# A change to a kernel

A Trainium2 kernel in raw Bass. Each change is traced through the code before it is run; then its result is given, and at the end why.

## The inputs

From the reference program:

~~~python
D_MODEL = 1024
BATCH = 1
SEQ = 128
DEPTH = 2
DEC_BATCH = 1
DEC_SEQ = 256
PAST_LEN = 128
GRID_W = 64
HEAD_DIM = 64
N_Q_HEADS = 8
N_KV_HEADS = 2
GROUP = N_Q_HEADS // N_KV_HEADS
ATT_W = N_Q_HEADS * HEAD_DIM
KV_W = N_KV_HEADS * HEAD_DIM
N_FREQ = HEAD_DIM // 4
ROPE_THETA = 10000.0
CONV_W = 512
POOL_W = 512
POOL_SIZES = (2, 4, 8, 16)
POOL_GROUPS = 4
POOL_GC = POOL_W // POOL_GROUPS
N_BRANCH = 4
BRANCH_W = 512
D_FF = -(-(8 * D_MODEL) // (3 * 256)) * 256
BLOCK = 128
WINDOW = 128
EPS = 1e-6
NEG = -1e30
kernel_name = "hybrid_diffusion_prefix_trunk_step"
_drawn_inputs = setup_inputs
def setup_inputs(seed: int = 0) -> dict:
    key = jax.random.key(seed)
    ks = jax.random.split(key, 32)
    n = lambda k, s, sc: jax.random.normal(k, s, jnp.float32) * sc
    n_in = 2 * ATT_W + 4 * KV_W + 3 * CONV_W + POOL_W + N_BRANCH * D_MODEL
    cshape = (DEC_BATCH, DEPTH, PAST_LEN, N_KV_HEADS, HEAD_DIM)
    return {
        'x_prompt': n(ks[0], (BATCH, SEQ, D_MODEL), 1.0),
        'x_sample': n(ks[1], (DEC_BATCH, DEC_SEQ, D_MODEL), 1.0),
        'cache_k_attn': n(ks[2], cshape, 1.0),
        'cache_v_attn': n(ks[3], cshape, 1.0),
        'cache_k_win': n(ks[4], cshape, 1.0),
        'cache_v_win': n(ks[5], cshape, 1.0),
        'c': n(ks[6], (DEC_BATCH, D_MODEL), 1.0),
        'c_ctx': n(ks[7], (D_MODEL,), 1.0),
        'w_mod': n(ks[8], (DEPTH, D_MODEL, 6 * D_MODEL), 0.5 * D_MODEL ** -0.5),
        'b_mod': n(ks[9], (DEPTH, 6 * D_MODEL), 0.01),
        'g_mix': 1.0 + n(ks[10], (DEPTH, D_MODEL), 0.02),
        'g_ffn': 1.0 + n(ks[11], (DEPTH, D_MODEL), 0.02),
        'w_in': n(ks[12], (DEPTH, D_MODEL, n_in), D_MODEL ** -0.5),
        'gq_attn': 1.0 + n(ks[13], (DEPTH, HEAD_DIM), 0.02),
        'gk_attn': 1.0 + n(ks[14], (DEPTH, HEAD_DIM), 0.02),
        'gq_win': 1.0 + n(ks[15], (DEPTH, HEAD_DIM), 0.02),
        'gk_win': 1.0 + n(ks[16], (DEPTH, HEAD_DIM), 0.02),
        'sink_win': n(ks[17], (DEPTH, N_Q_HEADS), 0.5),
        'conv_w': n(ks[18], (DEPTH, 3, CONV_W), 3 ** -0.5),
        'pool_w': n(ks[19], (DEPTH, POOL_GROUPS, POOL_GC, POOL_GC), POOL_GC ** -0.5),
        'pool_scale': 1.0 + n(ks[20], (DEPTH, POOL_W), 0.1),
        'w_branch': n(ks[21], (DEPTH, N_BRANCH, BRANCH_W, D_MODEL), BRANCH_W ** -0.5),
        'w_out': n(ks[22], (DEPTH, D_MODEL, D_MODEL), D_MODEL ** -0.5),
        'w_gate_up': n(ks[23], (DEPTH, D_MODEL, 2 * D_FF), D_MODEL ** -0.5),
        'w_down': n(ks[24], (DEPTH, D_FF, D_MODEL), D_FF ** -0.5),
    }
def setup_inputs(seed=0):
    import zlib
    import numpy as np
    out = dict(_drawn_inputs(seed))
    spreads = {}
    factors = {'cache_k_attn': 6.536,
     'cache_v_attn': 5.238,
     'cache_k_win': 5.266,
     'cache_v_win': 4.307,
     'b_mod': 3.164,
     'g_mix': 2.835,
     'g_ffn': 7.342,
     'gq_attn': 8.0,
     'gk_attn': 2.848,
     'gq_win': 8.0,
     'gk_win': 2.725,
     'sink_win': 8.0,
     'pool_scale': 2.87}
    for name, (base, spread) in spreads.items():
        noise = np.random.default_rng([zlib.crc32(name.encode()), seed]).standard_normal(out[name].shape)
        drawn = base * np.exp(spread * noise) if base else spread * noise
        out[name] = __import__('jax').numpy.asarray(drawn.astype(out[name].dtype))
    for name, factor in factors.items():
        out[name] = (out[name] * factor).astype(out[name].dtype)
    return out
~~~

## The kernel

This version passes the check below. Parts that the changes do not touch are left out, as marked.

~~~python
from contextlib import ExitStack
import numpy as np
import concourse.bass as bass
import concourse.mybir as mybir
P = 128
F32 = mybir.dt.float32
F32R = mybir.dt.float32r
ALU = mybir.AluOpType
ACT = mybir.ActivationFunctionType
AXX = mybir.AxisListType.X
DEPTH = 2
D = 1024
DC = D // P
T_LAT, T_CTX = 256, 128
T = T_LAT + T_CTX
# ... lines 16 to 37 left out
RING = 4
SLAB = 2048
LAT, CTX = slice(0, T_LAT), slice(T_LAT, T)
HALF_SWAP = [i ^ N_FREQ for i in range(32)]
V_BMOD, V_GMIX, V_GFFN, V_CONV, V_PSC, V_GAIN = 0, 48, 56, 64, 76, 80
NV = 84
NVX = NV + 4
M_SH1, M_SC1, M_G1, M_SH2, M_SC2, M_G2 = range(0, 48, 8)
# ... lines 46 to 74 left out
DOTS = 34
GATE_SLABS, GATE_DOTS = 5, 14
# ... lines 77 to 85 left out
def plan():
    units, slab_of = [], []
    def add(kind, indices, K, slab):
        slab_of.append(slab)
        for j, i in enumerate(indices):
            units.append(dict(kind=kind[j] if isinstance(kind, tuple) else kind, i=i, K=K,
                              part=j, slab=len(slab_of) - 1, shape=slab[0]))
# ... lines 93 to 122 left out
    U = len(units)
# ... lines 124 to 132 left out
    for i, at in reversed(list(enumerate((6, 7, 7, 7, 8, 9, 10, 11, 12, 13)))):
# ... lines 134 to 192 left out
        for at, what, y in ((F + 4 + 2 * x, "dot_", x), (F + 5 + 2 * x, "load_", x + 2)):
# ... lines 194 to 196 left out
        at = base["down"] + 1 + 2 * (x - 20)
# ... lines 198 to 206 left out
UNITS, SLABS, HOOKS, MID, BASE, LAST_UNIT, GATE_HOOKS = plan()
U, S = len(UNITS), len(SLABS)
# ... lines 209 to 236 left out
def columns(arrays):
    def cols(a):
        return a.reshape(DEPTH, -1, P)
    gains = [np.tile(arrays[n], (1, 2))[:, None, :] for n in ("gq_attn", "gk_attn", "gq_win", "gk_win")]
    swapped = [g[:, :, np.arange(P) ^ N_FREQ] for g in gains]
    v = np.concatenate([cols(arrays[n]) for n in ("b_mod", "g_mix", "g_ffn", "conv_w", "pool_scale")] + gains + swapped, axis=1)
# ... lines 243 to 248 left out
N_F, N_D = BASE["a"], BASE["down"]
assert U % RING == 0 and S % RING == 0
class Signal:
    def __init__(self, sem, per_layer, before=0, step=1):
        self.sem, self.per_layer, self.before, self.step = sem, per_layer, before, step
    def __call__(self, l, k):
        return self.sem, (l * self.per_layer + (k + self.before + 1)) * self.step
class Steps:
    def __init__(self, sem, sizes, name):
        self.sem, self.sizes, self.name = sem, sizes, name
# ... lines 259 to 271 left out
def program(nc, io, sizes):
    with ExitStack() as ctx:
        base = (nc.sbuf_base + 63) // 64 * 64
        top = base
        def place(name, shape, dt=F32, at=None):
            nonlocal top
            size = (2 if dt == mybir.dt.bfloat16 else 4) * int(np.prod(shape[1:]))
            size = (size + 31) // 32 * 32
            if at is None:
                at, top = top, top + size
            place.end = at + size
            return nc.alloc_sbuf_tensor_at(name, shape, dt, offset=at)
        raw = place("raw", [P, RING, SLAB])
        w_hi = place("w_hi", [P, RING, DC * P], F32R)
        w_lo = place("w_lo", [P, RING, DC * P], F32R)
# ... lines 287 to 292 stand in the diff
        br_hi = place("br_hi", [P, 16, T], F32R, at=G)
        br_lo = place("br_lo", [P, 16, T], F32R, at=G + 16 * T * 4)
        Z = G + 2 * 16 * T * 4
        merged = place("merged", [P, DC, T], at=Z)
        gate_t = place("gate_t", [P, 4, T], at=Z + DC * T * 4)
        assert place.end <= top
        Q1 = G + 8 * T * 4
        q_sq = place("q_sq", [P, 2, T], at=Q1)
        q_raw = place("q_raw", [P, 3, T], at=place.end)
        k_lo0 = place("k_lo0", [P, PAST + T], F32R, at=place.end)
        assert place.end - (PAST + T) * 4 >= Q1 + 4 * T * 4
        pw = place("pw", [P, CC, P], at=place.end)
        assert place.end <= Q1 + 8 * T * 4
        ZL = 1 + T_LAT + 1 + T_CTX + 1
        PL = 16 + T_LAT + 16 + T_CTX + 16
        pin = place("pin", [P, 2, PL], at=Z)
        ps_a = place("ps_a", [P, PL], at=place.end)
        ps_b = place("ps_b", [P, PL], at=place.end)
        cz = place("cz", [P, ZL], at=place.end)
        cy = place("cy", [P, 2, ZL - 1], at=place.end)
        cu = place("cu", [P, 2, T], at=place.end)
        cgb = place("cgb", [P, 2, T], at=place.end)
        assert place.end <= top, (place.end, top)
        nx = place("nx", [P, 4, T], at=Z)
        nf = place("nf", [P, 4, T], at=place.end)
        c_raw = place("c_raw", [2 * DC, P], at=G)
        cond_sg = place("cond_sg", [2 * DC, 2, P], at=place.end)
        start_w = place("start_w", [P, 4, SLAB], at=place.end)
        assert place.end <= Z
# ... lines 322 to 325 left out
        x_acc = place("x_acc", [P, T], at=place.end)
# ... lines 327 to 332 left out
        q_mix = place("q_mix", [P, 4, T], at=place.end)
        k_past = place("k_past", [P, 2, KVW], at=place.end)
        q_rot = place("q_rot", [P, T_LAT], at=place.end)
        k_out = place("k_out", [P, 2, KVW], at=place.end)
        assert place.end <= top
        mod_w = place("mod_w", [P, 2, SLAB], at=q_at + 3 * T * 4)
        next_row = place("next_row", [P, 2, 2 * P], at=place.end)
# ... lines 340 to 352 left out
        vec_all = place("vec_all", [P, DEPTH, NVX])
        vec = place("vec", [P, NVX])
        modc = place("modc", [P, 48, 2])
        gain = place("gain", [P, 2, DC, 2])
# ... lines 357 to 377 left out
        tr = psum("tr", [P, 2, 512])
        def signal(name, per_layer, before=0, step=1):
            return Signal(ctx.enter_context(nc.semaphore(name)), per_layer, before, step)
# ... lines 381 to 386 left out
        unit_done = signal("unit_done", U, before=RING)
        x_stat = signal("x_stat", 2)
        x_bcast = signal("x_bcast", 2)
# ... lines 390 to 402 left out
        hi_ready = signal("hi_ready", U)
        h_hi_ready = signal("h_hi_ready", 16)
# ... lines 405 to 424 left out
        ff_hi = signal("ff_hi", FC)
        cond_tanh = signal("cond_tanh", 0)
        lo_ready = signal("lo_ready", U, before=8)
        vec_ready = signal("vec_ready", 1)
# ... lines 429 to 434 stand in the diff
        k_ready = signal("k_ready", 2)
        past_split = signal("past_split", 2)
        qk_split = signal("qk_split", 10)
        v_ready = signal("v_ready", 2)
# ... lines 439 to 446 left out
        dot_both = signal("dot_both", 0, before=1)
        dot_ready = signal("dot_ready", DOTS // 2, before=1)
        cond_row_ready = signal("cond_row_ready", 0)
        gain_ready = signal("gain_ready", 5)
# ... lines 451 to 478 left out
        vals_in = signal("vals_in", 1, step=16 * 2)
# ... lines 480 to 500 left out
        def gate_dot(l, i):
            return (GATE_DOTS + DOTS) * l + i
        def own_dot(l, i):
            return gate_dot(l, GATE_DOTS) + (0 if l else OWN_FIRST) + i
        def next_dot(i):
            return GATE_DOTS + (i if i < OWN_FIRST else i + 8)
# ... lines 507 to 521 left out
        def load_mod(engine, w, l, at, done):
            rows = io["w_mod_pack"][l, at].rearrange("a p c -> p (a c)")
            for part in (slice(SLAB // 2, SLAB), slice(0, SLAB // 2)):
                engine.dma_start(w[:, part], rows[:, part]).then_inc(done, 16)
        def weights_of(n, to):
            u = UNITS[n]
            K, j, slot = u["K"], u["part"], u["slab"] % RING
# ... lines 529 to 533 left out
        def load_x(engine, s):
            part = slice(2 * s, 2 * s + 2)
            engine.dma_start(x[:, part, :].rearrange("p c t -> p (c t)"),
                             io["x_t"][:, part, :].rearrange("p c t -> p (c t)")).then_inc(x_in[s].sem, 16)
        @block.sync
        def _(sp):
            def slab(l, s, it=0, per=0):
                slot = s % RING
                layer = l % DEPTH if s < 2 and not isinstance(l, int) else l
                before, wrap = (s - RING) % S, U if s < RING else 0
                sp.wait_ge(*lo_ready(l, LAST_UNIT[before] - wrap + it * (2 * per)))
                dst, done = raw[:, slot, :], slab_in[slot].sem
# ... lines 546 to 548 left out
                for part in (slice(0, half), slice(half, 2 * half)):
                    sp.dma_start(dst[:, part], rows[:, part]).then_inc(done, 16)
# ... lines 551 to 596 left out
            for d in range(DC):
                sp.wait_ge(*x_ready(DEPTH - 1, 8 + d))
                sp.dma_start(io["y_t"][:, d, :], x[:, d, :]).then_inc(y_stored.sem, 16)
            sp.wait_ge(*kv_stored(DEPTH - 1, 0))
            sp.wait_ge(*y_stored(0, DC - 1))
        @block.tensor
        def _(pe):
            def parts(n, k):
                K = UNITS[n]["K"]
# ... lines 606 to 629 left out
            def unit(l, n, it=0, per=0):
                u = UNITS[n]
                pe.wait_ge(*lo_ready(l, n + it * per))
                first, last = u.get("first", True), u.get("last", True)
# ... lines 634 to 665 left out
            def normed_chunk(l, n, which, k):
                pe.wait_ge(*h_hi_ready(l, 8 * which + k))
# ... lines 668 to 673 left out
                pe.wait_ge(*h_ready(l, 8 * which + k))
# ... lines 675 to 679 left out
            def statistics(l, which):
                pe.wait_ge(*x_summed(l, 7 * which - 1))
                pe.wait_ge(*x_squared(l, 8 * which - 1))
                for t in range(TT):
                    part = slice(P * t, P * t + P)
# ... lines 685 to 691 left out
            def broadcast(l, which):
                pe.wait_ge(*x_rs_ready(l, which))
                for t in range(TT):
                    ins = pe.transpose(tr[:, 0, P * t:P * t + P], x_rs[:, t:t + 1].broadcast_to([P, P]), ident)
                ins.then_inc(x_bcast.sem, 1)
# ... lines 697 to 710 left out
            def hook(l, what, i, it):
# ... lines 712 to 744 left out
                elif what == "kout":
                    pe.wait_ge(*k_ready(l, i))
                    claim(0)
                    pe.transpose(tr[:, 0, 0:P], q_mix[:, i, CTX], ident).then_inc(k_turned.sem, 1)
                    reader[0] = k_out_ready(l, i)
                elif what == "cache":
                    pe.wait_ge(*past_in(l, 0))
                    claim(0)
                    pe.transpose(tr[:, 0, 0:P], k_past[:, i, :], ident).then_inc(past_turned.sem, 1)
# ... lines 754 to 813 left out
            def start_chunk(k, units=range(N_Q, N_Q + 3)):
                pe.wait_ge(*h_ready(0, k))
# ... lines 816 to 858 left out
            for l in range(DEPTH):
# ... lines 860 to 887 left out
                for k in range(DC):
                    normed_chunk(l, N_F, 1, k)
                unit(l, N_F + 3)
                with pe.Fori(0, 4) as it:
                    for n in range(N_F + 4, N_F + 12):
                        unit(l, n, it, 8)
                        after(l, n, it)
                for n in range(N_F + 36, N_D):
                    unit(l, n)
                    after(l, n)
                for n in range(N_D, U):
                    if n < N_D + 8 and n % 2 == 0:
                        pe.wait_ge(*ff_split(l, UNITS[n]["k0"] + UNITS[n]["K"] - 1))
                    unit(l, n)
                if l < DEPTH - 1:
# ... lines 903 to 910 left out
        def _(act):
# ... lines 912 to 918 left out
            def post(l, n, it=0, per=0):
# ... lines 920 to 922 left out
                if kind in ("out", "proj", "b", "gc"):
                    if kind == "b":
                        k = i + it * 4
                        act.wait_ge(*ff_prod(l, k))
                        c = bass.ds(k, 1) if per else slice(i, i + 1)
# ... lines 928 to 937 stand in the diff
                    if i >= 2:
                        act.wait_ge(*q_stat(l, i - 2))
                    act.activation(q_sq[:, i % 2, :], ps, ACT.Square)
                    if i >= 3:
# ... lines 942 to 949 left out
                elif kind == "pv":
# ... lines 951 to 954 left out
                    act.copy(pin[:, i % 2, 16:16 + T_LAT], ps[:, LAT])
                    act.copy(pin[:, i % 2, 32 + T_LAT:32 + T], ps[:, CTX]).then_inc(pool_in.sem, 1)
                elif kind == "gate":
# ... lines 958 to 963 left out
                    act.activation(gate_t[:, i % 4, :], ps, ACT.Tanh, scale=0.5).then_inc(gate_ready.sem, 1)
                elif kind == "a":
                    act.activation(ff_t[:, i % 2, :], ps, ACT.Tanh, scale=0.5).then_inc(ff_tanh.sem, 1)
# ... lines 967 to 969 left out
            def square(l, k):
                act.wait_ge(*x_ready(l, k))
                if k % 8 == 1:
                    act.wait_ge(*x_stat(l, k // 8))
# ... lines 974 to 979 stand in the diff
                        act.wait_ge(*attn_ready(l, NA - 1))
                    else:
                        act.wait_ge(*mod_sum(0, i - 1))
                    load_mod(act, gate_w[:, :], l, slice(8 + i, 9 + i), mod_in.sem)
                elif what == "cond_gate":
                    act.wait_ge(*attn_ready(l, NA - 1))
                    act.wait_ge(*kv_stored(l, 0))
                    act.dma_start(cond_all[:, :, :].rearrange("p c k -> p (c k)"),
                                  cond_row.rearrange("c k -> (c k)").unsqueeze(0).broadcast_to([P, 2 * D])).then_inc(cond_in.sem, 16)
                elif what == "load_gate":
                    if l or i >= 2:
                        act.wait_ge(*dot_both(0, gate_dot(l, i) - 2))
# ... lines 992 to 998 left out
                elif what == "load_next":
                    j = i + it * 4
                    act.wait_ge(*dot_both(0, next_dot(i) - 2 + it * 4))
                    load_chunk(act, mod_t[:, i % 2, :], (l + 1) % DEPTH, bass.ds(j, 1) if i < 6 else slice(i, i + 1),
# ... lines 1003 to 1009 left out
                elif what == "kout":
                    act.wait_ge(*k_turned(l, i))
                    act.copy(k_out[:, i, :], tr[:, 0, 0:P]).then_inc(k_out_ready.sem, 1)
                elif what == "cache":
                    act.wait_ge(*past_turned(l, i))
                    act.copy(k_hi[:, i, 0:PAST], tr[:, 0, 0:P]).then_inc(past_hi.sem, 1)
# ... lines 1016 to 1019 left out
                elif what == "scores":
# ... lines 1021 to 1025 left out
                    for n, c in enumerate(cs):
                        for g in range(2):
                            k, r = len(cs) * g + n, 2 * t + g
                            ins = act.activation(prob[:, i % 2, g, nk * n:nk * n + nk], sc[:, g, nk * n:nk * n + nk], ACT.Exp,
                                                 scale=q_rs[:, 2 + 4 * m + c, r:r + 1], bias=s_nm[i % 2][:, k:k + 1],
# ... lines 1031 to 1034 left out
                elif what == "probsT":
# ... lines 1036 to 1041 left out
                    act.copy(prob_t[:, i % 2, :, 0:nb, :], tr[:, :, 0:P * nb].rearrange("p g (b q) -> p g b q", b=nb))\
# ... lines 1043 to 1046 left out
                elif what == "conv":
                    act.wait_ge(*conv_ready(l, i))
                    act.copy(br_hi[:, i, LAT], cy[:, i % 2, 0:T_LAT])
                    act.copy(br_hi[:, i, CTX], cy[:, i % 2, T_LAT + 1:T + 1]).then_inc(conv_hi.sem, 1)
                elif what == "poolsplit":
                    act.wait_ge(*pooled(l, i))
                    n = BASE["pv"] + 8 * (i // 2) + i % 2
                    act.activation(br_hi[:, 4 + i, :], bank[:, (n + 1) % RING, 0:T], ACT.Identity,
# ... lines 1055 to 1068 stand in the diff
                    high(l, which, d)
                    if which == 0 and d == 4:
                        split(l, LOOKAHEAD)
            def slot(l, n, it=0, per=0):
                if n + LOOKAHEAD >= U:
                    if l < DEPTH - 1:
                        split(l + 1, n + LOOKAHEAD - U)
                elif n:
                    split(l, n + LOOKAHEAD, it, per)
                run_hooks(act, l, n, it, hook, ("cond_gate", "load_gate", "load", "mod", "load_next", "load_own"), MID[n])
                post(l, n, it, per)
            for s in range(2):
                load_x(act, s)
            act.dma_start(sink[:, :, :].rearrange("p l h -> p (l h)"),
                          io["sink_win"].rearrange("l h -> (l h)").unsqueeze(0).broadcast_to([P, DEPTH * NQ]))\
                .then_inc(sink_in.sem, 16)
            act.wait_ge(*cond_cols_in(0, 0))
            act.activation(cond_t[:, 0, :], cond_t[:, 1, :], ACT.Tanh, scale=0.5).then_inc(cond_tanh.sem, 1)
            act.wait_ge(*cond_rows_in(0, 1))
            act.activation(cond_sg[:, 0, :], c_raw[:, :], ACT.Tanh, scale=0.5).then_inc(cond_tanh.sem, 1)
# ... lines 1089 to 1096 left out
                if k >= 2:
                    act.wait_ge(*start_col(0, k - 2))
                act.copy(next_row[:, k % 2, :], start_bank[k % 4][:, 0:2 * P]).then_inc(start_row_ready.sem, 1)
            start_row(0)
# ... lines 1101 to 1122 stand in the diff
                    slot(l, n)
                for it in range(2):
                    for n in range(N_AC, N_AC + 16):
                        slot(l, n, it, 16)
                for d in range(4, DC):
                    merged_chunk(l, d)
                for n in range(N_O, N_F):
                    slot(l, n)
                norm(l, 1)
                for n in range(N_F, N_F + 4):
                    slot(l, n)
                with act.Fori(0, 4) as it:
                    for n in range(N_F + 4, N_F + 12):
                        slot(l, n, it, 8)
                for n in range(N_F + 36, U):
                    slot(l, n)
                if l < DEPTH - 1:
                    norm(l + 1, 0)
        @block.vector
        def _(dve):
            chain = Steps(dve_step, sizes, "dve")
            def split(l, n, it=0, per=0):
# ... lines 1145 to 1147 left out
                dve.tensor_tensor(to, src, hi.bitcast(F32), ALU.subtract).then_inc(lo_ready.sem, 1)
            def lo_part(to, x_, hi, scale=None):
                if scale is None:
                    return dve.tensor_tensor(to, x_, hi.bitcast(F32), ALU.subtract)
                return dve.scalar_tensor_tensor(to, x_, scale, hi.bitcast(F32), ALU.mult, ALU.subtract)
            def residual(l, n, k):
# ... lines 1154 to 1156 left out
                if k >= 8:
                    dve.wait_ge(*dot_ready(0, own_dot(l, k - 8) // 2))
                for c, part in enumerate((LAT, CTX)):
                    xs = x[:, k % 8, part]
                    ins = dve.scalar_tensor_tensor(xs, bank[:, b, part], modc[:, g, c:c + 1], xs, ALU.mult, ALU.add)
                ins.then_inc(x_ready.sem, 1)
            def before_split(l, n, it, per):
# ... lines 1164 to 1169 left out
                elif kind == "down" and u["last"]:
                    dve.wait_ge(*unit_done(l, n))
                    residual(l, n, 8 + i)
                elif kind == "b":
                    dve.wait_ge(*unit_done(l, n + it * per))
                    dve.wait_ge(*ff_made[i % 2])
                    dve.tensor_tensor(ff_f[:, i % 2, :], ff_s[:, i % 2, :], ps, ALU.mult).then_inc(ff_prod.sem, 1)
# ... lines 1177 to 1183 left out
                elif kind == "proj":
# ... lines 1185 to 1188 left out
                    if b == 0:
                        dve.scalar_tensor_tensor(merged[:, d, :], t, 1.0, ps, ALU.add, ALU.mult).then_inc(merge_begun.sem, 1)
                    else:
                        dve.scalar_tensor_tensor(t, t, 1.0, ps, ALU.add, ALU.mult).then_inc(merge_product.sem, 1)
# ... lines 1193 to 1231 left out
            def hook(l, what, i, it):
                if what == "sel":
                    dve.wait_ge(*mod_col(0, i))
                    c = slice(16 + 2 * i, 18 + 2 * i)
                    mod_columns(c, sc[:, i % 2, :], 1 + i % 2, vec[:, c], mod_added(0, i), mod_ready.sem)
                elif what in ("dot_gate", "dot_next", "dot_own"):
# ... lines 1238 to 1243 left out
                    if i % 2 == 0:
                        dve.wait_ge(*dot_ready(0, pair - 1))
                    dve.wait_ge(*dot_both(0, j - 1))
                    for c, (sem, value) in enumerate((dot_first(0, j), dot_both(0, j))):
# ... lines 1248 to 1251 left out
                    if i % 2:
# ... lines 1253 to 1261 left out
                        dve.scalar_tensor_tensor(modc[:, c, :], dot_sums[:, :, :], 0.5,
                                                 b.unsqueeze(2).broadcast_to([P, 2, 2]), ALU.mult, ALU.add)\
                            .then_inc(dot_ready.sem, 1)
# ... lines 1265 to 1267 left out
                elif what == "stat":
# ... lines 1269 to 1275 left out
                    if i < 2:
                        dve.tensor_scalar(q_ms[i % 2], ms, EPS, None, ALU.add).then_inc(q_ms_ready.sem, 1)
                    else:
                        dve.tensor_scalar(q_ms[i % 2], ms, EPS, SCALE ** -2, ALU.add, ALU.mult).then_inc(q_ms_ready.sem, 1)
# ... lines 1280 to 1290 left out
                    dve.tensor_tensor(mix[:, LAT], mix[:, LAT], q_rot[:, :], ALU.add).then_inc(q_mixed.sem, 1)
                elif what == "rnorm":
# ... lines 1293 to 1295 left out
                    dve.tensor_tensor(mix, mix, tr[:, 0, 0:T], ALU.mult).then_inc(k_ready.sem, 1)
                elif what == "cache":
                    dve.wait_ge(*past_hi(l, i))
                    lo_part(k_lo[i][:, 0:PAST], tr[:, 0, 0:P], k_hi[:, i, 0:PAST]).then_inc(past_split.sem, 1)
# ... lines 1300 to 1307 left out
                elif what == "scores":
# ... lines 1309 to 1323 left out
                    negated = dve.scalar_tensor_tensor(nm, s_max[:, 0:2 * n].rearrange("p (g c) -> p g c", g=2), -1.0, rs,
                                                       ALU.mult, ALU.mult)
                    if m == 0:
                        negated.then_inc(max_ready.sem, 1)
                    else:
# ... lines 1329 to 1332 left out
                        dve.tensor_tensor(s_sd[:, 0:2 * n].rearrange("p (g c) -> p g c", g=2), nm, two, ALU.subtract)\
                            .then_inc(max_ready.sem, 1)
                elif what == "scale":
# ... lines 1336 to 1339 left out
                    if m:
                        dve.wait_ge(*sink_exp(l, i - NA // 2))
                        s = chain.made(dve.tensor_tensor(total, total, s_se[:, 0:2 * n], ALU.add))
# ... lines 1343 to 1345 left out
                    for k in range(2 * n):
                        v = prob[:, i % 2, k // n, nk * (k % n):nk * (k % n) + nk]
                        ins = dve.tensor_scalar(v, v, s_r[:, k:k + 1], None, ALU.mult)
# ... lines 1349 to 1352 left out
                elif what == "conv":
                    dve.wait_ge(*conv_hi(l, i))
                    lo_part(br_lo[:, i, LAT], cy[:, i % 2, 0:T_LAT], br_hi[:, i, LAT])
                    lo_part(br_lo[:, i, CTX], cy[:, i % 2, T_LAT + 1:T + 1], br_hi[:, i, CTX]).then_inc(conv_split.sem, 1)
                elif what == "pooldiff":
# ... lines 1358 to 1360 left out
                    for at, m in ((16, T_LAT), (32 + T_LAT, T_CTX)):
                        ins = dve.scalar_tensor_tensor(p[:, at:at + m], src[:, at:at + m], 1.0 / w, p[:, at:at + m],
                                                       ALU.mult, ALU.subtract)
                    ins.then_inc(pool_ready.sem, 1)
                elif what == "poolsplit":
                    n = BASE["pv"] + 8 * (i // 2) + i % 2
                    dve.wait_ge(*pool_hi(l, i))
                    lo_part(br_lo[:, 4 + i, :], bank[:, (n + 1) % RING, 0:T], br_hi[:, 4 + i, :],
                            vec[:, V_PSC + i:V_PSC + i + 1]).then_inc(pool_split.sem, 1)
            def mean_square(l, which):
# ... lines 1371 to 1415 stand in the diff
                    before_split(l, n, it, per)
                if n + LOOKAHEAD >= U:
                    if l < DEPTH - 1:
                        split(l + 1, n + LOOKAHEAD - U)
                elif n:
                    split(l, n + LOOKAHEAD, it, per)
                run_hooks(dve, l, n, it, hook, ("sel", "dot_gate", "dot_next", "dot_own"), MID[n])
                if not first:
                    before_split(l, n, it, per)
                after_split(l, n, it, per)
# ... lines 1426 to 1428 left out
            dve.nop().then_inc(dot_ready.sem, 1)
            s = chain.made(dve.memset(cond[:, :, :], 0.0))
            dve.wait_ge(*cond_tanh(0, 0))
            s = chain.made(dve.scalar_tensor_tensor(cond_t[:, 0, :], cond_t[:, 0, :], 1.0, cond_t[:, 1, :], ALU.add, ALU.mult))
            dve.wait_ge(*s)
            for c in range(2):
                dve.tensor_scalar(cond[:, :, c], cond_t[:, 0, DC * c:DC * c + DC], 0.5, None, ALU.mult)\
                    .then_inc(cond_ready.sem, 1)
            dve.wait_ge(*cond_tanh(0, 1))
            dve.scalar_tensor_tensor(cond_sg[:, 1, :], cond_sg[:, 0, :], 1.0, c_raw[:, :], ALU.add, ALU.mult)\
                .then_inc(cond_row_ready.sem, 1)
            for k in range(1, DC):
                dve.wait_ge(*start_squared(0, k))
                if k == 1:
                    dve.tensor_tensor(x_acc[:, :], x_sq[:, 0, :], x_sq[:, 1, :], ALU.add).then_inc(start_added.sem, 1)
                else:
                    dve.wait_ge(*start_added(0, k - 2))
                    dve.tensor_tensor(x_acc[:, :], x_acc[:, :], x_sq[:, k % 2, :], ALU.add).then_inc(start_added.sem, 1)
            def vectors(l, at):
                dve.tensor_copy(vec[:, :], vec_all[:, bass.ds(at, 1), :].rearrange("p a v -> p (a v)"))\
                    .then_inc(vec_ready.sem, 1)
                dve.wait_ge(*vec_ready(l, 0))
            def sinks(at):
                s = chain.made(dve.tensor_scalar(nsink[:, :], sink[:, bass.ds(at, 1), :].rearrange("p a v -> p (a v)"),
                                                 -1.0, None, ALU.mult))
                dve.wait_ge(*s)
            def start_columns(k):
                g = start_group(k)
                dve.wait_ge(*start_col(0, k))
                mod_columns(slice(2 * g, 2 * g + 2), start_bank[k % 4], 2 + k % 4, vec_all[:, 0, 2 * g:2 * g + 2],
                            start_summed(0, k), start_ready.sem)
            mean_square(0, 0)
# ... lines 1461 to 1503 stand in the diff
            dve.wait_ge(*loaded_all(0, 0))
            for l in range(DEPTH):
                for n in range(0, N_AC):
                    slot(l, n)
                for it in range(2):
                    for n in range(N_AC, N_AC + 16):
# ... lines 1510 to 1515 stand in the diff
                norm(l, 1)
                for n in range(N_F, N_F + 4):
                    slot(l, n)
                with dve.Fori(0, 4) as it:
                    chain.enter("ffn", it)
# ... lines 1521 to 1527 stand in the diff
                    vectors(l + 1, (l + 1) % DEPTH)
                    sinks((l + 1) % DEPTH)
                    norm(l + 1, 0)
                    split(l + 1, LOOKAHEAD)
        @block.gpsimd
        def _(pool):
            chain = Steps(pool_step, sizes, "pool")
            def add_square(l, k):
# ... lines 1536 to 1538 left out
                if k % 8 == 1:
                    pool.tensor_tensor(x_acc[:, :], x_sq[:, 0, :], x_sq[:, 1, :], ALU.add).then_inc(x_summed.sem, 2)
                    return
                pool.wait_ge(*x_summed(l, k // 8 * 7 + k % 8 - 1))
                pool.tensor_tensor(x_acc[:, :], x_acc[:, :], x_sq[:, k % 2, :], ALU.add).then_inc(x_summed.sem, 1)
            def window(l, i):
# ... lines 1545 to 1548 left out
                s = chain.made(pool.tensor_tensor(ps_a[:, 1:PL], p[:, 0:PL - 1], p[:, 1:PL], ALU.add))
                src, dst, size, lo = ps_a, ps_b, 2, 1
                while size < w:
# ... lines 1552 to 1554 left out
                    s = chain.made(pool.tensor_tensor(dst[:, a:b], src[:, a - hf:b - hf], src[:, a + hf:b + hf], ALU.add))
# ... lines 1556 to 1558 left out
                for sq_, at, step in ((0, 16, T_LAT - 8), (1, 32 + T_LAT, T_CTX - 8)):
                    for e in range(2):
                        v = src[:, at + e * step:at + e * step + 8]
                        ins = pool.tensor_tensor(v, v, edge[:, 2 * sq_ + e, :], ALU.mult)
                ins.then_inc(window_sums.sem, 1)
            def merge(l, i, it):
# ... lines 1565 to 1570 left out
                pool.tensor_tensor(m, m, gate_t[:, d % 4, :], ALU.add).then_inc(merge_done.sem, 1)
            def rms(l, which):
                pool.wait_ge(*x_ms_ready(l, which))
                pool.tensor_tensor(x_rs, x_ms, exponent[:, 0:1].broadcast_to([P, TT]), ALU.pow).then_inc(x_rs_ready.sem, 1)
            pool.memset(h_lo[:, 6:8, :].bitcast(F32), 0.0).then_inc(zeros_ready.sem, 1)
            pool.wait_ge(*chain.made(pool.memset(exponent[:, :], -0.5)))
            rms(0, 0)
# ... lines 1578 to 1584 stand in the diff
                for m, name in enumerate(("attn", "win")):
                    pool.dma_start(vals[:, m, 0, :], io["cache_v_" + name][0, l].rearrange("t h c -> t (h c)"))\
                        .then_inc(vals_in.sem, 16)
                pool.dma_start(pw[:, :, :], io["pool_w"][l].rearrange("g c e -> c g e")).then_inc(pw_in.sem, 16)
                for i in range(10):
                    pool.wait_ge(*q_ms_ready(l, i))
                    pool.tensor_tensor(q_rs[:, i, :], q_ms[i % 2], exponent[:, 0:1].broadcast_to([P, 2 * TT]), ALU.pow)\
# ... lines 1592 to 1607 left out
                with pool.If(l < DEPTH - 1):
                    rms(l + 1, 0)
                chain.leave(DEPTH)
SHAPES_OUT = {
    "y_t": (P, DC, T),
    "k_attn": (1, DEPTH, T_CTX, NKV, HD), "v_attn": (1, DEPTH, T_CTX, NKV, HD),
    "k_win": (1, DEPTH, T_CTX, NKV, HD), "v_win": (1, DEPTH, T_CTX, NKV, HD),
# ... lines 1615 to 1621 left out
def kernel(**inputs):
# ... lines 1623 to 1628 left out
    arrays["w_mod_t"] = np.ascontiguousarray(arrays["w_mod"].transpose(0, 2, 1)).reshape(DEPTH, 48, P, D)
# ... lines 1630 to 1639 left out
~~~

## The check

Each version is built for the chip and then run in the instruction-level simulator with its race detector on. The run must end, and the outputs must be finite and agree with the reference within bounds. A version can fail by a data race, a semaphore race, a deadlock, NaN or inf, wrong values, a read of memory that it has not written, or a refusal by the build. The simulator fills memory that was never written with NaN and refuses most reads of bytes that still belong to an earlier tile.

## Change 1, to the kernel above

~~~diff
--- before.py
+++ after.py
@@ -287,6 +287,7 @@
         x = place("x", [P, DC, T])
         h_hi = place("h_hi", [P, DC, T], F32R)
         h_lo = place("h_lo", [P, DC, T], F32R)
+        xg = place("xg", [P, DC, T], at=place.end - DC * T * 4)
         G = top
         f_hi = place("f_hi", [P, FC, T], F32R)
         f_lo = place("f_lo", [P, FC, T], F32R)
@@ -429,6 +430,7 @@
         x_ms_ready = signal("x_ms_ready", 2)
         start_added = signal("start_added", 0)
         x_normed = signal("x_normed", 16)
+        x_gained = signal("x_gained", 16, before=-8)
         h_ready = signal("h_ready", 16)
         q_ms_ready = signal("q_ms_ready", 10)
         q_mixed = signal("q_mixed", 10)
@@ -928,10 +930,13 @@
                         act.mul(f_hi[:, c, :].rearrange("p a t -> p (a t)"), ff_f[:, i % 2, :], 0.5).then_inc(ff_hi.sem, 1)
                     if kind == "out":
                         square(l, i)
+                        gained(l, 1, i)
                     return
                 if kind == "down":
                     if u["last"]:
                         square(l, 8 + i)
+                        if l < DEPTH - 1:
+                            gained(l + 1, 0, i)
                     return
                 act.wait_ge(*unit_done(l, n + it * per))
                 if kind == "norm":
@@ -974,6 +979,12 @@
                 elif l or k:
                     act.wait_ge(*x_summed(l, (k - 2) // 8 * 7 + (k - 2) % 8))
                 act.activation(x_sq[:, k % 2, :], x[:, k % 8, :], ACT.Square).then_inc(x_squared.sem, 1)
+            def gained(l, which, d):
+                if d == 0:
+                    act.wait_ge(*gain_ready(l, 4 if which else 3))
+                for c, part in enumerate((LAT, CTX)):
+                    ins = act.activation(xg[:, d, part], x[:, d, part], ACT.Identity, scale=gain[:, which, d, c:c + 1])
+                ins.then_inc(x_gained.sem, 1)
             def hook(l, what, i, it):
                 if what == "load":
                     if i == 0:
@@ -1055,14 +1066,17 @@
                                    scale=vec[:, V_PSC + i:V_PSC + i + 1]).then_inc(pool_hi.sem, 1)
             def high(l, which, d):
                 shift = (M_SH1, M_SH2)[which]
-                if which == 0 and d % 2 == 0:
-                    act.wait_ge(*gain_ready(l, d // 2))
-                elif d == 0:
-                    act.wait_ge(*gain_ready(l, 4))
                 act.wait_ge(*x_normed(l, 8 * which + d))
                 for c, part in enumerate((LAT, CTX)):
+                    ins = act.activation(h_hi[:, d, part], nx[:, d % 4, part], ACT.Identity, bias=modc[:, shift + d, c:c + 1])
+                ins.then_inc(h_hi_ready.sem, 1)
+            def start_high(d):
+                if d % 2 == 0:
+                    act.wait_ge(*gain_ready(0, d // 2))
+                act.wait_ge(*x_normed(0, d))
+                for c, part in enumerate((LAT, CTX)):
                     ins = act.activation(h_hi[:, d, part], nx[:, d % 4, part], ACT.Identity,
-                                         scale=gain[:, which, d, c:c + 1], bias=modc[:, shift + d, c:c + 1])
+                                         scale=gain[:, 0, d, c:c + 1], bias=modc[:, M_SH1 + d, c:c + 1])
                 ins.then_inc(h_hi_ready.sem, 1)
             def norm(l, which):
                 for d in range(DC):
@@ -1101,22 +1115,22 @@
             split(0, 0)
             split(0, 1)
             start_row(1)
-            high(0, 0, 0)
-            high(0, 0, 1)
+            start_high(0)
+            start_high(1)
             split(0, 2)
             start_row(2)
             start_row(3)
-            high(0, 0, 2)
+            start_high(2)
             start_row(4)
-            high(0, 0, 3)
+            start_high(3)
             start_row(5)
-            high(0, 0, 4)
+            start_high(4)
             start_row(6)
             start_row(7)
-            high(0, 0, 5)
-            high(0, 0, 6)
+            start_high(5)
+            start_high(6)
             split(0, LOOKAHEAD)
-            high(0, 0, 7)
+            start_high(7)
             act.wait_ge(*cond_stored(0, 0))
             for l in range(DEPTH):
                 for n in range(0, N_AC):
@@ -1371,45 +1385,55 @@
                 dve.wait_ge(*x_stat(l, which))
                 dve.tensor_scalar(x_ms, tr[:, 0, 0:TT], EPS, None, ALU.add).then_inc(x_ms_ready.sem, 1)
             full = {}
-            def gains(l, which, d, n, columns_in, k):
-                sc_, g_ = (M_SC1, M_SC2)[which], (V_GMIX, V_GFFN)[which]
-                dve.wait_ge(*columns_in)
-                dve.scalar_tensor_tensor(gain[:, which, d:d + n, :], modc[:, sc_ + d:sc_ + d + n, :], 1.0,
-                                         vec[:, g_ + d:g_ + d + n].unsqueeze(2).broadcast_to([P, n, 2]),
+            def start_gains(d, k):
+                dve.wait_ge(*start_ready(0, d + 1))
+                dve.scalar_tensor_tensor(gain[:, 0, d:d + 2, :], modc[:, M_SC1 + d:M_SC1 + d + 2, :], 1.0,
+                                         vec[:, V_GMIX + d:V_GMIX + d + 2].unsqueeze(2).broadcast_to([P, 2, 2]),
                                          ALU.add, ALU.mult).then_inc(gain_ready.sem, 1)
-                dve.wait_ge(*gain_ready(l, k))
-            def normed(l, which, d):
+                dve.wait_ge(*gain_ready(0, k))
+            def start_normed(d):
                 if d >= 4:
-                    dve.wait_ge(*h_hi_ready(l, 8 * which + d - 4))
+                    dve.wait_ge(*h_hi_ready(0, d - 4))
                 dve.tensor_tensor(nx[:, d % 4, :], x[:, d, :], tr[:, 0, 0:T], ALU.mult).then_inc(x_normed.sem, 1)
-            def whole(l, which, d):
-                shift = (M_SH1, M_SH2)[which]
-                dve.wait_ge(*x_normed(l, 8 * which + d))
+            def start_whole(d):
+                dve.wait_ge(*x_normed(0, d))
                 for c, part in enumerate((LAT, CTX)):
-                    ins = dve.tensor_scalar(nf[:, d % 4, part], nx[:, d % 4, part], gain[:, which, d, c:c + 1],
-                                            modc[:, shift + d, c:c + 1], ALU.mult, ALU.add)
+                    ins = dve.tensor_scalar(nf[:, d % 4, part], nx[:, d % 4, part], gain[:, 0, d, c:c + 1],
+                                            modc[:, M_SH1 + d, c:c + 1], ALU.mult, ALU.add)
                 full[d] = chain.made(ins)
-            def low(l, which, d):
+            def start_low(d):
                 dve.wait_ge(*full[d])
-                dve.wait_ge(*h_hi_ready(l, 8 * which + d))
+                dve.wait_ge(*h_hi_ready(0, d))
                 lo_part(h_lo[:, d, :], nf[:, d % 4, :], h_hi[:, d, :]).then_inc(h_ready.sem, 1)
-            def norm(l, which):
+            def gains(l, which):
                 if which:
                     dve.wait_ge(*mod_ready(0, GATE_SLABS - 1))
-                    gains(l, 1, 0, DC, dot_ready(0, gate_dot(l, GATE_DOTS - 1) // 2), 4)
-                for d in range(DC + 1):
-                    if which == 0 and d % 2 == 0 and d < DC:
-                        if d:
-                            low(l, 0, d - 1)
-                        gains(l, 0, d, 2, dot_ready(0, (GATE_DOTS + DOTS) // 2 - 1), d // 2)
-                    if d == 0:
-                        dve.wait_ge(*x_bcast(l, which))
+                    dve.wait_ge(*dot_ready(0, gate_dot(l, GATE_DOTS - 1) // 2))
+                else:
+                    dve.wait_ge(*dot_ready(0, next_dot(15) // 2))
+                sc_, g_ = (M_SC1, M_SC2)[which], (V_GMIX, V_GFFN)[which]
+                dve.scalar_tensor_tensor(gain[:, which, :, :], modc[:, sc_:sc_ + DC, :], 1.0,
+                                         vec_all[:, l, g_:g_ + DC].unsqueeze(2).broadcast_to([P, DC, 2]),
+                                         ALU.add, ALU.mult).then_inc(gain_ready.sem, 1 if which else 4)
+            def normed(l, which, d):
+                dve.wait_ge(*x_gained(l, 8 * which + d))
+                if d >= 4:
+                    dve.wait_ge(*h_ready(l, 8 * which + d - 4))
+                dve.tensor_tensor(nx[:, d % 4, :], xg[:, d, :], tr[:, 0, 0:T], ALU.mult).then_inc(x_normed.sem, 1)
+            def low(l, which, d):
+                shift = (M_SH1, M_SH2)[which]
+                dve.wait_ge(*h_hi_ready(l, 8 * which + d))
+                for c, part in enumerate((LAT, CTX)):
+                    ins = dve.scalar_tensor_tensor(h_lo[:, d, part], nx[:, d % 4, part], modc[:, shift + d, c:c + 1],
+                                                   h_hi[:, d, part].bitcast(F32), ALU.add, ALU.subtract)
+                ins.then_inc(h_ready.sem, 1)
+            def norm(l, which):
+                dve.wait_ge(*x_bcast(l, which))
+                for d in range(DC + 2):
                     if d < DC:
                         normed(l, which, d)
-                    if d and (which or d % 2 or d == DC):
-                        low(l, which, d - 1)
-                    if d < DC:
-                        whole(l, which, d)
+                    if d >= 2:
+                        low(l, which, d - 2)
             def slot(l, n, it=0, per=0):
                 first = UNITS[n]["kind"] == "down" or (UNITS[n]["kind"] == "out" and n != N_O)
                 if first:
@@ -1461,43 +1485,43 @@
             dve.wait_ge(*vectors_in(0, 0))
             vectors(0, 0)
             dve.wait_ge(*x_bcast(0, 0))
-            normed(0, 0, 0)
+            start_normed(0)
             start_columns(0)
-            normed(0, 0, 1)
+            start_normed(1)
             split(0, 0)
             split(0, 1)
             start_columns(1)
-            gains(0, 0, 0, 2, start_ready(0, 1), 0)
-            whole(0, 0, 0)
-            low(0, 0, 0)
-            whole(0, 0, 1)
-            low(0, 0, 1)
+            start_gains(0, 0)
+            start_whole(0)
+            start_low(0)
+            start_whole(1)
+            start_low(1)
             split(0, 2)
             for d in range(2, 6):
-                normed(0, 0, d)
+                start_normed(d)
             start_columns(2)
             start_columns(3)
-            gains(0, 0, 2, 2, start_ready(0, 3), 1)
-            whole(0, 0, 2)
-            low(0, 0, 2)
-            whole(0, 0, 3)
-            low(0, 0, 3)
-            normed(0, 0, 6)
-            normed(0, 0, 7)
+            start_gains(2, 1)
+            start_whole(2)
+            start_low(2)
+            start_whole(3)
+            start_low(3)
+            start_normed(6)
+            start_normed(7)
             start_columns(4)
             start_columns(5)
-            gains(0, 0, 4, 2, start_ready(0, 5), 2)
-            whole(0, 0, 4)
-            low(0, 0, 4)
-            whole(0, 0, 5)
+            start_gains(4, 2)
+            start_whole(4)
+            start_low(4)
+            start_whole(5)
             start_columns(6)
             start_columns(7)
-            gains(0, 0, 6, 2, start_ready(0, 7), 3)
-            low(0, 0, 5)
-            whole(0, 0, 6)
-            low(0, 0, 6)
-            whole(0, 0, 7)
-            low(0, 0, 7)
+            start_gains(6, 3)
+            start_low(5)
+            start_whole(6)
+            start_low(6)
+            start_whole(7)
+            start_low(7)
             split(0, LOOKAHEAD)
             dve.wait_ge(*sink_in(0, 0))
             sinks(0)
@@ -1510,6 +1534,7 @@
                         slot(l, n, it, 16)
                 for d in range(4, DC):
                     merged_chunk(l, d)
+                gains(l, 1)
                 for n in range(N_O, N_F):
                     slot(l, n)
                 mean_square(l, 1)
@@ -1521,7 +1546,11 @@
                     for n in range(N_F + 4, N_F + 12):
                         slot(l, n, it, 8)
                     chain.leave(4)
-                for n in range(N_F + 36, U):
+                for n in range(N_F + 36, N_D):
+                    slot(l, n)
+                if l < DEPTH - 1:
+                    gains(l + 1, 0)
+                for n in range(N_D, U):
                     slot(l, n)
                 if l < DEPTH - 1:
                     mean_square(l + 1, 0)
@@ -1578,7 +1607,7 @@
             pool.wait_ge(*loaded_all(0, 0))
             with pool.Fori(0, DEPTH) as l:
                 chain.enter("layer", l)
-                pool.wait_ge(*gain_ready(l, 3))
+                pool.wait_ge(*h_ready(l, 7))
                 for m, name in enumerate(("attn", "win")):
                     pool.dma_start(k_past[:, m, :], io["cache_k_" + name][0, l].rearrange("t h c -> t (h c)"))\
                         .then_inc(past_in.sem, 16)
~~~

### Trace

1. Hunks in order.
- Placement: `xg`, [P, 8, 384] F32, at `place.end - DC*T*4`, which is the bytes of `h_lo`.
- New semaphore `x_gained` (16 per layer, before=-8).
- ACT `post`: `gained(l, 1, i)` after an "out" square, `gained(l + 1, 0, i)` after a last "down" square.
- ACT `gained`: reads `x` and `gain`, writes `xg`.
- ACT `high`: loses its `gain_ready` wait and its scale; `start_high` keeps the old form.
- DVE: old helpers become `start_*`; new `gains`, `normed`, `low`, `norm`, with no `whole`/`nf` inside layers.
- DVE body: `gains(l, 1)` before the out units, `gains(l + 1, 0)` before the down units.
- Pool: `gain_ready(l, 3)` becomes `h_ready(l, 7)` ahead of the `k_past` DMAs.

2. Alias. `h_lo` has 8*384*4 = 12288 bytes, a multiple of 32, so `xg[:, d, :]` is exactly `h_lo[:, d, :]`. No space is added. `top` is unchanged because `at` is given, and `G = top` still follows `h_lo`.

3. Can `gained(l, 1, 0)` overwrite `h_lo` while TensorE still reads it for the first norm? `square(l, 0)` waits `x_ready(l, 0)`, raised by `residual` after the first out unit's result. The gate units that read h come earlier in the TensorE queue, and the Trainium skill's TensorE page states that matmuls start and complete in program order. The h reads are therefore over. For `gained(l+1, 0, 0)` the h readers are the a/b units, all before `N_D`; its `square` waits `x_ready(l, 8)`, raised after the last part of the first down output. Closed for h.

4. Do the out units themselves read `h_lo`, as the home of the split `merged`? `merged_chunk` and `parts` are left out. The printed loop handles only chunks 4 to 7 after the AC units, so chunks 0 to 3 are split earlier, while gate units may still need h. That sits badly with `h_lo` as the destination, but no printed line names it. This remains a residual doubt.

5. Counts of `gain_ready` (5 per layer). The start gives 4; `gains(0, 1)` gives 5, and `gained(0, 1, 0)` waits `gain_ready(0, 4)` = 5. `gains(1, 0)` adds 4, giving 9, and `gained(1, 0, 0)` waits `gain_ready(1, 3)` = 5+4 = 9. `gains(1, 1)` gives 10, and the wait is 10. Every increment is on DVE, in order.

6. Counts of `x_gained`: value = 16l + k - 7. k = 8 in layer 0 gives 1 and k = 15 gives 8. Layer 1, k = 0 gives 9 and k = 8 gives 17. ACT issues 8 for (0,1), then 8 for (1,0), then 8 for (1,1). They match, and layer 1 calls no `gained(2, 0)`.

7. Does DVE wait on itself in the earlier `gains`? `gains(l + 1, 0)` waits `dot_ready(0, next_dot(15) // 2)`. Hooks lie at `F + 4 + 2 * x`, so x = 15 is at F+34, the last trip of the ffn loop (n = F+10, trip 3). Dynamic loads reach `i + it*4` = 5+12 = 17, all as "next", which puts `OWN_FIRST` above 15; then next_dot(15) = 29 and pair 14. The wait value is 14+2 = 16: the opening nop plus 15 pairs. This is met before the down units. Dots 0 to 15 cover the SH1 and SC1 columns.

8. `gains(l, 1)` waits `gate_dot(l, 13) // 2`: pair 6 in layer 0, and 61//2 = 30 in layer 1, value 32 = 1+7+17+7. Are all 14 gate dots issued before `N_O`? The gate-hook positions lie in left-out lines. If any lay in the out units DVE would hang. `GATE_HOOKS` is a separate plan for gate work; G1 from the mod slabs is needed by the first residual, but SH2/SC2 need not be. The printed lines do not settle this.

9. Removed wait: old DVE `norm` waited the last dot pair, 23. Who now orders the G1 columns of layer 1, written by next dots 16 to 23, before `residual(1, ...)`? The first gate dot of layer 1 has i even, pair 24, and executes `dve.wait_ge(*dot_ready(0, pair - 1))`, which is pair 23. `gains(1, 1)` waits still later. The columns land before the first out residual.

10. Inside `norm`, first trips: normed(0), normed(1), normed(2), then low(0). `normed(d)` waits `x_gained`, reads `xg[:, d]` and `tr` after `x_bcast`, and writes `nx[:, d % 4]`. ACT `high(d)` waits `x_normed`. `low(d)` waits `h_hi_ready`, so normed(d) has completed, its read of `xg[:, d]` included, before `h_lo[:, d]` is written over it. d = 4 reuses nx slot 0 after `h_ready(8w)`, which follows both the ACT read (`h_hi_ready`) and the low read. The last trips, d = 8 and 9, do low(6) and low(7). Every wait names an earlier event.

11. Is `modc` shift visible to ACT in `high`, with its `gain_ready` wait gone? `x_normed` comes from DVE after `gains` waited on the dots, and `gained` at d = 0 already waited for `gain_ready`. SH2's two slab columns have `mod_ready` ahead of `gains(l, 1)`. Ordered.

12. Other write-after-read pairs. `gain[:, 1]` is rewritten in layer 1 after DVE saw `x_gained` of (0,1). `gain[:, 0]` is rewritten by `gains(1, 0)` after `start_low` saw `h_hi_ready(0, 7)` and waited `full[7]`. `x` chunks read by `gained` are next rewritten by `residual`, after `normed` waited `x_gained` for every d. `nx` at Z is first written after `x_bcast`, as in the old `normed`.

13. Layer-1 gains in `vec_all[:, 1, ...]`: `vectors(l + 1)` later copies the same tensor with no fresh load wait, after `vectors_in` and `loaded_all` were waited. The bytes are there. Shapes [P,8,2] agree across gain, modc and the broadcast.

14. Pool: `h_ready(l, 7)` = 16l+8 is reached after `start_low(7)` or `low(l, 0, 7)`, which follow all dots of the previous layer on DVE; the Trainium skill gives VectorE a strict FIFO queue. It is a later point than `gain_ready(l, 3)`, and what it needs from Pool, `rms` included, is issued before. With `gain_ready` now jumping before the down units, keeping the old wait would have been too early; the new wait avoids that.

15. Operands. `gained` uses Identity with a per-partition scale and no bias, as `poolsplit` does. `low` has two SBUF tensors and an SBUF column, all from partition 0, and writes F32R. Values: (nx + shift) - h_hi, with nx = x*gain*rs, is the same sum up to rounding.

16. Weighing: every printed count and hazard closes. The riskiest new access is ACT's write of `xg` over `h_lo` during the out and down units, closed for h by `act.wait_ge(*x_ready(l, k))` and TensorE order. Doubts are the left-out home of split `merged` (a race) and the gate-dot positions (a hang). The forecast is a pass.

Verdict before the run: it passes the check (chance of passing: 80 in 100).

### Result

The version passed the check. It also gave the right result on a Trainium2 chip.

## Why change 1 passed

A near version failed with a data race:

~~~text
RaceCondition: Single-core race (core 0)
WRITE(vals_82) without proper synchronization with prior op READ(mod_w_90) which is PE instruction #133, but this WRITE is only synchronized with PE instructions through #125. The current op is SDMA packets on SWDGE queue 0 (qPoolDynamic) engines 0,1,2,3,4,5,6,7,8,9,10,11,12,13,14,15 (#2 on engine 0).
Prior Instruction I-1296 :  PE Matmult out=[dt.float32@tr_set+98816:[[1024, 32], [1, 256]]] in=[dt.float32@mod_w_90_set+2816:[[4096, 128], [1, 256]], dt.float32@cond_100_set+96:[[256, 128], [1, 32]]] start_tensor_calc=True stop_tensor_calc=False tile_size=(128, 32) tile_position=(0, 96) 
[cut]
~~~

From that version to this one:

~~~diff
--- before.py
+++ after.py
@@ -934,7 +934,8 @@
                     return
                 if kind == "down":
-                    if u["last"] and l < DEPTH - 1:
+                    if u["last"]:
                         square(l, 8 + i)
-                        gained(l + 1, 0, i)
+                        if l < DEPTH - 1:
+                            gained(l + 1, 0, i)
                     return
                 act.wait_ge(*unit_done(l, n + it * per))
@@ -1607,5 +1608,5 @@
             with pool.Fori(0, DEPTH) as l:
                 chain.enter("layer", l)
-                pool.wait_ge(*x_normed(l, 7))
+                pool.wait_ge(*h_ready(l, 7))
                 for m, name in enumerate(("attn", "win")):
                     pool.dma_start(k_past[:, m, :], io["cache_k_" + name][0, l].rearrange("t h c -> t (h c)"))\
~~~

The near version broke it in Pool's layer prologue. After the new wait, Pool issues the `vals` loads, and the message shows that `vals` shares bytes with `mod_w`, which TensorE reads in the start phase.

The old wait, `gain_ready(l, 3)`, was raised in layer 0 by the call that is now `start_gains(6, 3)`, after `start_columns(7)`. The passing version waits `h_ready(l, 7)`: in layer 0 value 8, raised by `start_low(7)`. On the VectorE queue that also follows `start_columns(7)`, whose wait is `start_col(0, 7)`. Matmuls complete in program order (Trainium skill, TensorE), so start matmuls queued before that signal have finished reading, if TensorE raises it; the line that does so is left out.

The near version waited `x_normed(l, 7)`. `start_normed(7)` stands before `start_columns(4)` to `start_columns(7)`, so only earlier start work is covered. The message agrees: the SWDGE write to `vals` is synchronized with PE "only ... through #125", while matmul #133 reads `mod_w`. That #133 is one of the later start rows is likely; its code is left out.

The rule comes from code and message: a DMA over reused bytes whose last reader is another engine's instruction needs a signal that follows that reader. The near version's other difference, the last layer's `square`, does not bear on this message.

The trace in hindsight. The forecast was right. Step 14 decided the replaced Pool wait: `h_ready(l, 7)` is 16l+8 and later than `gain_ready(l, 3)` in the start code. But it looked mainly at the previous layer's dots; it never named `mod_w` under `vals` or walked `start_columns(4)` to `start_columns(7)`, the hazard the near version met.

Its "keeping the old wait would have been too early" is not run and unproven: value 9 does come before the down units, but Pool is already held by `rms(l + 1, 0)`, which waits `x_ms_ready` after them.

The recounts 5, 9, 10; 1, 9, 17; 16 and 32 hold. Steps 4 and 8 rested on left-out lines; the pass settles both doubts in the simulator.

To carry over. When a wait that guards a DMA into reused bytes is moved to another signal, check in the startup code too that the new signal is raised after the last read of the old tensor there, not merely late in the same norm.
